# A change to a kernel

A Trainium2 kernel in raw Bass. Each change is traced through the code before it is run; then its result is given, and at the end why.

## The inputs

From the reference program:

~~~python
D_MODEL = 1024
BATCH = 1
SEQ = 512
DEPTH = 1
CHUNK = 64
Q_BLOCK = 128
EPS = 1e-6
H_M = 4
W_M = D_MODEL // 2
DH_M = W_M // H_M
CONV_K = 4
H_F = 8
W_F = D_MODEL // 2
DH_F = W_F // H_F
D_FF = (8 * D_MODEL + 3 * 256 - 1) // (3 * 256) * 256
IN_SIZES = (W_M, W_M, W_M, W_M, H_M, H_M, W_F, W_F, W_F, H_F, D_MODEL, D_MODEL)
N_IN = sum(IN_SIZES)
MF_OFF = 4 * W_M + H_M
FF_OFF = 4 * W_M + 2 * H_M + 3 * W_F
kernel_name = "hybrid_mlstm_fox_block"
_drawn_inputs = setup_inputs
def setup_inputs(seed: int = 0) -> dict:
    key = jax.random.key(seed)
    ks = jax.random.split(key, 16)
    def dense(k, shape, fan_in):
        return jax.random.normal(k, shape, jnp.float32) * fan_in ** -0.5
    def gain(k, shape):
        return 1.0 + 0.02 * jax.random.normal(k, shape, jnp.float32)
    x = jax.random.normal(ks[0], (BATCH, SEQ, D_MODEL), jnp.float32)
    norm1_g = gain(ks[1], (DEPTH, D_MODEL))
    w_in = dense(ks[2], (DEPTH, D_MODEL, N_IN), D_MODEL)
    b_in = 0.02 * jax.random.normal(ks[3], (DEPTH, N_IN), jnp.float32)
    b_in = b_in.at[:, MF_OFF:MF_OFF + H_M].add(jnp.linspace(3.0, 6.0, H_M))
    b_in = b_in.at[:, FF_OFF:FF_OFF + H_F].add(jnp.linspace(2.0, 6.0, H_F))
    conv_w = dense(ks[4], (DEPTH, CONV_K, 2 * W_M), CONV_K)
    conv_b = 0.02 * jax.random.normal(ks[5], (DEPTH, 2 * W_M), jnp.float32)
    mlstm_norm_g = gain(ks[6], (DEPTH, W_M))
    w_br_mlstm = dense(ks[7], (DEPTH, W_M, D_MODEL), W_M)
    w_br_fox = dense(ks[8], (DEPTH, W_F, D_MODEL), W_F)
    w_out = dense(ks[9], (DEPTH, D_MODEL, D_MODEL), D_MODEL)
    norm2_g = gain(ks[10], (DEPTH, D_MODEL))
    w_gate = dense(ks[11], (DEPTH, D_MODEL, D_FF), D_MODEL)
    w_up = dense(ks[12], (DEPTH, D_MODEL, D_FF), D_MODEL)
    w_down = dense(ks[13], (DEPTH, D_FF, D_MODEL), D_FF)
    norm_f_g = gain(ks[14], (D_MODEL,))
    return {"x": x, "norm1_g": norm1_g, "w_in": w_in, "b_in": b_in,
            "conv_w": conv_w, "conv_b": conv_b, "mlstm_norm_g": mlstm_norm_g,
            "w_br_mlstm": w_br_mlstm, "w_br_fox": w_br_fox, "w_out": w_out,
            "norm2_g": norm2_g, "w_gate": w_gate, "w_up": w_up, "w_down": w_down,
            "norm_f_g": norm_f_g}
def setup_inputs(seed=0):
    import zlib
    import numpy as np
    out = dict(_drawn_inputs(seed))
    spreads = {}
    factors = {'norm1_g': 4.34,
     'conv_b': 52.859,
     'mlstm_norm_g': 8.0,
     'norm2_g': 4.102,
     'norm_f_g': 8.235}
    for name, (base, spread) in spreads.items():
        noise = np.random.default_rng([zlib.crc32(name.encode()), seed]).standard_normal(out[name].shape)
        drawn = base * np.exp(spread * noise) if base else spread * noise
        out[name] = jnp.asarray(drawn.astype(out[name].dtype))
    for name, factor in factors.items():
        out[name] = (out[name] * factor).astype(out[name].dtype)
    return out
~~~

## The kernel

This version passes the check below. Parts that the changes do not touch are left out, as marked.

~~~python
import numpy as np
import concourse.bass as bass
from concourse import mybir
from contextlib import ExitStack
F32 = mybir.dt.float32
F32R = mybir.dt.float32r
BF16 = mybir.dt.bfloat16
ACT = mybir.ActivationFunctionType
ALU = mybir.AluOpType
AX = mybir.AxisListType
P = 128
D = 1024
SEQ = 512
ROWS = SEQ // P
KD = D // P
HALF = D // 2
H_M, H_F = 4, 8
W_M = W_F = D // 2
DH_M, DH_F = W_M // H_M, W_F // H_F
KB = W_M // P
CONV_K = 4
D_FF = 2816
F_BLOCKS = D_FF // P
EPS = 1e-6
LANES = H_M + H_F
# ... lines 26 to 37 left out
RING = 4
STAGES = 2
AHEAD = 2
GRAN = 1024
def block_kernel(nc, x, norm1_g, w_in, b_in, conv_w, conv_b, mlstm_norm_g, w_br_mlstm,
# ... lines 43 to 46 left out
    w_g, w_u, w_d = w_gate[0], w_up[0], w_down[0]
# ... lines 48 to 50 left out
    slots, granules = [], []
    def slot(views, loads):
        for view in views:
            granules.append((len(slots), view))
        slots.append((len(granules), loads))
    def whole(n):
        return lambda st: st.rearrange("p (k c) -> p k c", k=n)
    def column_slot(w, col):
        src = w[:, col:col + 2 * P].rearrange("(k p) c -> p k c", p=P)
        views = [lambda st, j=j: whole(KD)(st)[:, :, j * P:(j + 1) * P] for j in range(2)]
        if not slots:
            half = KD // 2
            slot(views, [(lambda st, n=n: views[0](st)[:, n * half:(n + 1) * half, :], src[:, n * half:(n + 1) * half, 0:P])
                         for n in range(2)] + [(views[1], src[:, :, P:2 * P])])
        else:
            slot(views, [(whole(KD), src)])
    def row_slot(w, block, col):
        src = w[block * P:(block + 4) * P, col:col + HALF].rearrange("(k p) c -> p k c", p=P)
        slot([lambda st, j=j: whole(4)(st)[:, 2 * j:2 * j + 2, :] for j in range(2)],
             [(whole(4), src)])
# ... lines 71 to 77 left out
    G_GATE = len(granules)
# ... lines 79 to 89 left out
    for i in range(4):
        column_slot(w_in, C_FQK + 2 * P * i)
    G_MO = len(granules)
    for i in range(2):
        column_slot(w_in, C_MO + 2 * P * i)
    G_BR = len(granules)
    for i in range(4):
        column_slot(w_in, C_GM + 2 * P * i)
        column_slot(w_in, C_GF + 2 * P * i)
        slot([lambda st, j=j: whole(KD)(st)[:, :, j * P:(j + 1) * P] for j in range(2)],
             [(lambda st, n=n: whole(KD)(st)[:, n * KB:(n + 1) * KB, :],
               w[:, 2 * P * i:2 * P * (i + 1)].rearrange("(k p) c -> p k c", p=P))
              for n, w in enumerate((w_bm, w_bf))])
    G_OUT = len(granules)
    S_OUT = len(slots)
    for half in range(2):
# ... lines 106 to 114 stand in the diff
    for i in range(0, 2 * D_GRAN, 2):
        slot([lambda st, j=j: whole(4)(st)[:, 2 * j:2 * j + 2, :] for j in range(2)],
             [(lambda st, j=j: whole(4)(st)[:, 2 * j:2 * j + 2, :],
               w_d[f * P:(f + 2) * P, half * HALF:(half + 1) * HALF]
               .rearrange("(k p) c -> p k c", p=P))
              for j, (half, f) in enumerate(down[i:i + 2])])
    N_GRAN = len(granules)
    ctx = ExitStack()
    with ctx:
        base = (nc.sbuf_base + 31) // 32 * 32
        def at(name, shape, dtype, offset):
            return nc.alloc_sbuf_tensor_at(name, shape, dtype, offset=base + offset)
        K = 1024
# ... lines 128 to 132 left out
        B = A + 16896
        hT_hi = at("hT_hi", [P, KD, SEQ], F32R, B)
        hT_lo = at("hT_lo", [P, KD, SEQ], F32R, B + 16 * K)
        C = B + 32 * K
        stage = [at(f"stage{i}", [P, 2 * GRAN], F32, C + 8 * K * i) for i in range(STAGES)]
        C += 8 * K * STAGES
        w_hi = [at(f"w_hi{i}", [P, GRAN], F32R, C + 8 * K * i) for i in range(RING)]
        w_lo = [at(f"w_lo{i}", [P, GRAN], F32R, C + 8 * K * i + 4 * K) for i in range(RING)]
        G = C + 8 * K * RING
# ... lines 142 to 144 left out
        W = G + 8 * K
        work = [at(f"work{i}", [P, SEQ], F32, W + 2 * K * i) for i in range(6)]
        square_out = at("square_out", [P, D], F32, W + 8 * K)
        pT = at("pT", [P, 2, SEQ], F32, W)
        R = W + 12 * K
# ... lines 150 to 163 left out
        z_pad = at("z_pad", [P, CONV_K - 1 + SEQ], F32, R + 64 * K)
        gain_row = at("gain_row", [P, HALF], F32, R + 32 * K)
        N_E = sum(SEQ - P * j for j in range(ROWS))
        decay = [at(f"decay{i}", [P, N_E], F32, R + 56 * K + 5 * K * i) for i in range(2)]
        rows_both = at("rows_both", [P, 10 * P], F32R, R + 72 * K)
        m_both = at("m_both", [P, SEQ], F32R, R + 77 * K)
        m_rows = work[0]
        probs = [at(f"probs{i}", [P, SEQ], F32, R + 80 * K + 2 * K * i) for i in range(4)]
        mo_half_tanh = at("mo_half_tanh", [P, SEQ], F32, R + 70 * K)
        stab_masked = [at(f"stab_masked{i}", [P, SEQ], F32, R + 82 * K + 2 * K * i) for i in range(2)]
        vec_raw = at("vec_raw", [N_VEC, P], F32, R + 82 * K)
        upper = at("upper", [P, P], F32, R + 86 * K)
        ones = at("ones", [P, P], F32, R + 86 * K + 512)
        mixT_hi = at("mixT_hi", [P, KD, SEQ], F32R, R)
# ... lines 178 to 185 stand in the diff
            n = int(np.prod(shape[1:])) * (2 if dtype == BF16 else 4)
            t = at(name, shape, dtype, small_at[0])
            small_at[0] += (n + 31) // 32 * 32
            assert base + small_at[0] <= nc.sbuf_usable_end, small_at[0]
            return t
        ident = small("ident", [P, P])
        ident_b = small("ident_b", [P, P], BF16)
# ... lines 193 to 203 left out
        before = small("before", [P, ROWS, H_M])
# ... lines 205 to 218 left out
        psum = [ctx.enter_context(nc.psum_tensor(f"bank{i}", [P, 512], F32)) for i in range(8)]
        def sem(name):
            return ctx.enter_context(nc.semaphore(name))
        x_in = [sem(f"x_in{r}") for r in range(ROWS)]
        gain1_in, vec_in, gbias_in, vbias_in = (sem(n) for n in ("gain1_in", "vec_in", "gbias_in", "vbias_in"))
        first_in = [sem(f"first_in{n}") for n in range(2)]
        first_hi, first_lo = sem("first_hi"), sem("first_lo")
        gained, last_half = sem("gained"), sem("last_half")
        gain_spread = sem("gain_spread")
        gain2_in, gain3_in, xagain_in = sem("gain2_in"), sem("gain3_in"), sem("xagain_in")
        stage_in = [sem(f"stage_in{i}") for i in range(STAGES)]
        hi_split, lo_split, used = sem("hi_split"), sem("lo_split"), sem("granule_used")
        consts = sem("consts")
        vec_T, vec_ready = sem("vec_T"), sem("vec_ready")
        norm = [{n: sem(f"{n}_{i}") for n in ("squared", "summed", "rstd_ready", "xn_ready", "xn_T",
                                              "hT_hi_ready", "hT_lo_ready")} for i in range(3)]
        z_padded, conv_tap, conv_tanh, qk_ready = (sem(n) for n in ("z_padded", "conv_tap", "conv_tanh", "qk_ready"))
        v_ready, v_ones = sem("v_ready"), sem("v_ones")
        qk_hi_ready, qk_lo_ready = sem("qk_hi_ready"), sem("qk_lo_ready")
        fq_ready, fk_ready, mo_tanh, o_ready = (sem(n) for n in ("fq_ready", "fk_ready", "mo_tanh", "o_ready"))
        gate_rows_ready, gates_T, gates_ready = sem("gate_rows_ready"), sem("gates_T"), sem("gates_ready")
        gate_abs, gate_exp, gate_ln, log_f_ready = (sem(n) for n in ("gate_abs", "gate_exp", "gate_ln", "log_f_ready"))
        cum_done, frame_step, frame_T = sem("cum_done"), sem("frame_step"), sem("frame_T")
        rows_hi_ready, rows_lo_ready, rows_low_half = sem("rows_hi_ready"), sem("rows_lo_ready"), sem("rows_low_half")
        before_copied, m_scan, m_hi_ready, m_lo_ready = (sem(n) for n in ("before_copied", "m_scan", "m_hi_ready", "m_lo_ready"))
        m_columns, m_step, floor_ready = (sem(n) for n in ("m_columns", "m_step", "floor_ready"))
        m_spread, s_m, decay_exp, m_masked, weighted = (sem(n) for n in ("m_spread", "s_m", "decay_exp", "m_masked", "weighted"))
        num_m, den_step, h_m, h_squared, h_mean, h_rstd, y_m = (sem(n) for n in ("num_m", "den_step", "h_m", "h_squared", "h_mean", "h_rstd", "y_m"))
        y_mT, y_m32, ymT_hi_ready, ymT_lo_ready = (sem(n) for n in ("y_mT", "y_m32", "ymT_hi_ready", "ymT_lo_ready"))
        logits, fox_max, fox_exp, fox_norm, fox_T, fox_pv = (sem(n) for n in ("logits", "fox_max", "fox_exp", "fox_norm", "fox_T", "fox_pv"))
        fox_PT = [sem("fox_PT_high"), sem("fox_PT_low")]
        yfT_hi_ready, yfT_lo_ready = sem("yfT_hi_ready"), sem("yfT_lo_ready")
# ... lines 251 to 256 stand in the diff
            return i * (i + 1) // 2 + j
        def decay_at(j):
            return sum(SEQ - P * n for n in range(j))
        def wait_stage(eng, g):
            s = granules[g][0]
# ... lines 262 to 272 stand in the diff
        def half_keys(tile, q, low):
            blocks = tile[:, :, 0:(q + 1) * P].rearrange("p h (j t) -> p h j t", t=P)
            return blocks[:, :, :, low * HALF_ARRAY:(low + 1) * HALF_ARRAY]
        def half_rows(bank, q):
            return bank[:, 0:2 * (q + 1) * HALF_ARRAY].rearrange("p (h j t) -> p h j t", h=2, t=HALF_ARRAY)
        def normed(hT, bank, i, r, half):
            if i == 1:
                lo = r * P + half * HALF_ARRAY
                return (hT[:, :, lo:lo + HALF_ARRAY], psum[bank][:, :].rearrange("p (k c) -> p k c", k=KD))
            return (hT[:, 4 * half:4 * half + 4, r * P:(r + 1) * P], psum[bank][:, :].rearrange("p (k c) -> p k c", k=4))
        @block.sync
        def _(sp):
            def load_slot(s):
                for n, (view, src) in enumerate(slots[s][1]):
                    landed = first_in[n] if s == 0 and n < 2 else stage_in[s % STAGES]
                    sp.dma_start(view(stage[s % STAGES][:, :]), src).then_inc(landed, 16)
# ... lines 289 to 328 left out
        def _(pool):
# ... lines 330 to 389 left out
            for i in range(H_M + 1):
# ... lines 391 to 397 left out
                if i < H_M:
# ... lines 399 to 402 left out
                    pool.tensor_tensor(work[2][:, :], work[h % 2][:, :], work[h % 2][:, :],
                                       ALU.mult).then_inc(h_squared, 1)
# ... lines 405 to 408 left out
        def _(act):
            def square(i, src, r, halves):
                for half in halves:
# ... lines 412 to 414 left out
                    act.activation(square_out[:, 0:HALF], src[:, r, half * HALF:(half + 1) * HALF], ACT.Square,
                                   scale=D ** -0.5, accum_out=square_sum[:, r, half:half + 1]).then_inc(norm[i]["squared"], 1)
                    count_squares[i] += 1
            count_squares = [0, 0, 0]
            def take_hT_hi(i, r, halves=(0, 1)):
                for half in halves:
                    act.wait_ge(norm[i]["xn_T"], 2 * r + half + 1)
                    bank = norm_bank(i, r, half)
                    hi, rows = normed(hT_hi, bank, i, r, half)
                    act.activation(hi, rows, ACT.Copy).then_inc(norm[i]["hT_hi_ready"], 1)
# ... lines 425 to 434 stand in the diff
            def square_row(r):
                act.wait_ge(x_in[r], 16)
                if r:
                    act.wait_ge(norm[0]["squared"], r)
                act.activation(square_out[:, :], x_nat[:, r, :], ACT.Square, scale=D ** -0.5,
                               accum_out=square_sum[:, r, 0:1]).then_inc(norm[0]["squared"], 1)
# ... lines 441 to 443 left out
            for n, done in enumerate((first_hi, hi_split)):
                k = slice(n * KD // 2, (n + 1) * KD // 2)
                act.wait_ge(first_in[n], 16)
                act.activation(ring(w_hi, 0)[:, k, :], staged(0)[:, k, :], ACT.Copy).then_inc(done, 1)
# ... lines 448 to 583 left out
            for c in range(4):
                for n in range(6):
# ... lines 586 to 589 left out
                    act.wait_ge(used, g + 1)
# ... lines 591 to 593 left out
                    else:
                        b = 2 * c + n - 4
                        act.wait_ge(mix_step, 3 * b + 3)
                        act.activation(mixT_hi[:, b, :], mix_sum[b % 2][:, :], ACT.Copy, scale=0.5).then_inc(mix_hi_ready, 1)
            for n in range(6):
                split_hi(G_OUT + AHEAD + n)
# ... lines 600 to 602 left out
            for r in range(ROWS):
                if r == ROWS - 1:
                    for n in range(2):
                        split_hi(G_FFN + n)
                act.wait_ge(x1_ready, ROWS + r + 1)
                square(1, x1, r, (1,))
                if r >= 1:
# ... lines 610 to 634 stand in the diff
                        square(2, x1, r, (0,))
            for n in range(AHEAD):
                split_hi(N_GRAN - AHEAD + n)
            for r in range(ROWS):
                act.wait_ge(x2_ready, ROWS + r + 1)
                square(2, x1, r, (1,))
            act.wait_ge(gained, 2)
            act.wait_ge(norm[2]["rstd_ready"], ROWS)
            act.activation(x1[:, ROWS - 1, HALF:D], work[1][:, :], ACT.Copy,
                           scale=rstd[:, ROWS - 1:ROWS]).then_inc(last_half, 1)
        @block.vector
        def _(dve):
            def mean_of_squares(i, r, n_squares):
                dve.wait_ge(norm[i]["squared"], n_squares)
                dve.scalar_tensor_tensor(out=mean_sq[:, r:r + 1], in0=square_sum[:, r, 0:1], scalar=EPS,
                                         in1=square_sum[:, r, 1:2], op0=ALU.add, op1=ALU.add).then_inc(norm[i]["summed"], 1)
            def normalise(i, src, r, gain, dst):
                dve.wait_ge(norm[i]["rstd_ready"], r + 1)
                dve.scalar_tensor_tensor(out=dst, in0=src[:, r, :], scalar=rstd[:, r:r + 1], in1=gain[:, :],
                                         op0=ALU.mult, op1=ALU.mult).then_inc(norm[i]["xn_ready"], 1)
            def take_hT_lo(i, r, halves=(0, 1)):
                for half in halves:
                    dve.wait_ge(norm[i]["hT_hi_ready"], lo_count(i, r, half))
                    bank = norm_bank(i, r, half)
                    hi, rows = normed(hT_hi, bank, i, r, half)
                    lo, _ = normed(hT_lo, bank, i, r, half)
                    dve.tensor_tensor(lo, rows, hi.bitcast(F32), ALU.subtract).then_inc(norm[i]["hT_lo_ready"], 1)
            def split_lo(g):
                if g >= N_GRAN:
                    return
                dve.wait_ge(hi_split, g + 1)
                if g == 1:
                    dve.wait_ge(lo_split, 1)
                if g == G_GATE:
                    n = LANES + H_M
# ... lines 670 to 676 stand in the diff
                if r >= 2:
                    dve.wait_ge(norm[0]["xn_T"], 2 * (r - 1))
                for half in range(2):
                    cols = slice(half * HALF, (half + 1) * HALF)
                    dve.wait_ge(gain_spread, half + 1)
                    dve.scalar_tensor_tensor(out=xn[r % 2][:, cols], in0=x_nat[:, r, cols], scalar=rstd[:, r:r + 1],
                                             in1=psum[GAIN_BANKS[half]][:, :], op0=ALU.mult,
                                             op1=ALU.mult).then_inc(norm[0]["xn_ready"], 1)
# ... lines 685 to 689 left out
            split_lo(1)
# ... lines 691 to 698 left out
            dve.tensor_scalar(vec_half[:, :], psum[0][:, 0:N_VEC], 0.5, None, ALU.mult).then_inc(vec_ready, 1)
# ... lines 700 to 705 left out
            for g in range(G_MO):
# ... lines 707 to 745 left out
                if g == G_MV:
# ... lines 747 to 750 left out
                    def step(ins):
# ... lines 752 to 966 left out
            for c in range(4):
                for n in range(6):
                    if c or n >= 4:
                        split_lo(G_BR + 6 * c + n + AHEAD)
                    if n >= 4:
# ... lines 972 to 988 left out
                        dve.scalar_tensor_tensor(out=mixT_lo[:, b, :], in0=s[:, :], scalar=0.5,
                                                 in1=mixT_hi[:, b, :].bitcast(F32), op0=ALU.mult,
                                                 op1=ALU.subtract).then_inc(mix_lo_ready, 1)
            for n in range(6):
                if n == 4:
                    dve.wait_ge(used, G_OUT + 4)
                    dve.wait_ge(xagain_in, 16)
                split_lo(G_OUT + AHEAD + n)
            for r in range(ROWS):
                dve.tensor_tensor(x1[:, r, 0:HALF], x1[:, r, 0:HALF], psum[4 + r][:, :], ALU.add).then_inc(x1_ready, 1)
            dve.wait_ge(gain2_in, 16)
            for r in range(ROWS):
                if r == ROWS - 1:
                    for n in range(2):
                        split_lo(G_FFN + n)
                    dve.wait_ge(used, G_OUT + 8)
                else:
                    dve.wait_ge(row_out, r + 1)
                dve.tensor_tensor(x1[:, r, HALF:D], x1[:, r, HALF:D], psum[r][:, :], ALU.add).then_inc(x1_ready, 1)
                mean_of_squares(1, r, ROWS + r + 1)
                if r == ROWS - 1:
                    take_hT_lo(1, r - 1)
                if r >= 2:
                    dve.wait_ge(norm[1]["xn_T"], 2 * (r - 1))
                normalise(1, x1, r, gain_b, xn2[r % 2][:, :])
                if 1 <= r < ROWS - 1:
# ... lines 1015 to 1044 stand in the diff
                    for r in range(ROWS):
                        dve.tensor_tensor(x1[:, r, 0:HALF], x1[:, r, 0:HALF], psum[4 + r][:, :], ALU.add).then_inc(x2_ready, 1)
            for n in range(AHEAD):
                split_lo(N_GRAN - AHEAD + n)
            dve.wait_ge(gain3_in, 16)
            for r in range(ROWS - 1):
                dve.wait_ge(row_down, r + 1)
                dve.tensor_tensor(x1[:, r, HALF:D], x1[:, r, HALF:D], psum[r][:, :], ALU.add).then_inc(x2_ready, 1)
# ... lines 1053 to 1055 left out
            dve.tensor_tensor(work[0][:, :], x1[:, r, 0:HALF], gain_a[:, 0:HALF], ALU.mult).then_inc(gained, 1)
            dve.wait_ge(used, N_GRAN)
            dve.tensor_tensor(x1[:, r, HALF:D], x1[:, r, HALF:D], psum[r][:, :], ALU.add).then_inc(x2_ready, 1)
            dve.wait_ge(x2_ready, 2 * ROWS)
            dve.tensor_tensor(work[1][:, :], x1[:, r, HALF:D], gain_a[:, HALF:D], ALU.mult).then_inc(gained, 1)
# ... lines 1061 to 1063 left out
            dve.tensor_scalar(x1[:, r, 0:HALF], work[0][:, :], rstd[:, r:r + 1], None, ALU.mult).then_inc(norm[2]["xn_ready"], 1)
        @block.tensor
        def _(pe):
            freed = {}
            def take(bank, by):
                if bank in freed:
                    pe.wait_ge(*freed[bank])
                freed[bank] = by
            def three(o, a_hi, a_lo, b_hi, b_lo, first, last):
                pe.matmul(o, a_hi, b_hi, start=first, stop=False)
                pe.matmul(o, a_hi, b_lo, start=False, stop=False)
                return pe.matmul(o, a_lo, b_hi, start=False, stop=last)
# ... lines 1076 to 1089 left out
            def transpose_rows(i, tiles):
                def one(r):
                    if i:
                        pe.wait_ge(norm[i]["xn_ready"], r + 1)
                    for half in range(2):
                        if i == 0:
                            pe.wait_ge(norm[0]["xn_ready"], 2 * r + half + 1)
                        bank = norm_bank(i, r, half)
                        take(bank, (norm[i]["hT_lo_ready"], lo_count(i, r, half)))
                        for k in range(4):
                            c = (4 * half + k) * P
                            last = pe.transpose(psum[bank][:, k * P:(k + 1) * P], tiles[r % 2][:, c:c + P], ident[:, :])
                        last.then_inc(norm[i]["xn_T"], 1)
                return one
            def columns(g, bank, by, src_hi, src_lo, k0=0, n=KD, last_of_granule=True, times=slice(0, SEQ), halves_of=None):
                if times.start == 0:
                    take(bank, by)
                wh, wl = ring(w_hi, g), ring(w_lo, g)
                if g == G_GATE:
                    if halves_of is not None:
                        pe.wait_ge(norm[halves_of]["hT_lo_ready"], 4)
                    for k in range(n):
                        pe.matmul(psum[bank][:, times], wh[:, k, :], src_hi[:, k, times], start=k == 0, stop=False)
                        last = pe.matmul(psum[bank][:, times], wh[:, k, :], src_lo[:, k, times], start=False,
# ... lines 1114 to 1117 left out
                for k in range(n):
# ... lines 1119 to 1122 left out
                    last = three(psum[bank][:, times], wh[:, k0 + k, :], wl[:, k0 + k, :], src_hi[:, k, times],
# ... lines 1124 to 1126 left out
            def z_columns(g, bank, by):
                pe.wait_ge(lo_split, g + 1)
                columns(g, bank, by, hT_hi, hT_lo)
            def z_first_rows(i, g, bank, by):
                pe.wait_ge(*((lo_split, g + 1) if g else (first_lo, 1)))
                pe.wait_ge(norm[i]["hT_lo_ready"], 4 if i else 2)
                columns(g, bank, by, hT_hi, hT_lo, last_of_granule=False, times=slice(0, SEQ // 2),
                        halves_of=None if i else 0)
            def z_last_rows(i, g, bank):
                pe.wait_ge(norm[i]["hT_lo_ready"], 2 * ROWS)
                columns(g, bank, None, hT_hi, hT_lo, times=slice(SEQ // 2, SEQ))
            def row_product(g, bank, r, src_hi, src_lo, k0, first, last):
                wh, wl = ring(w_hi, g), ring(w_lo, g)
# ... lines 1140 to 1159 left out
            first = [(0, qk_bank(0), (z_padded, 1)), (1, qk_bank(1), (z_padded, 2)), (G_GATE, 1, (gate_rows_ready, 2))]
# ... lines 1161 to 1171 left out
            for g, b in qk_block.items():
# ... lines 1173 to 1176 left out
                if b == 1:
                    pe.wait_ge(gate_rows_ready, 2)
                    take(1, (frame_step, FRAME_STEPS))
                    for j in range(ROWS):
                        last = pe.transpose(psum[1][:, 16 * j:16 * j + 16], gate_rows[0:16, j * P:(j + 1) * P], ident[0:16, 0:16])
# ... lines 1182 to 1187 left out
            def keys_as_rows():
                pe.wait_ge(frame_step, FRAME_STEPS)
                for n, (a, z) in enumerate(ROW_CHUNKS):
# ... lines 1191 to 1195 left out
                    for m in range(a, z):
                        q = next(i for i in range(ROWS) if pair(i, i) >= m)
                        last = pe.transpose(psum[5 + n][0:LANES, (m - a) * P:(m - a + 1) * P],
                                            frame[:, ROWS * q + m - pair(q, 0), :], ident[:, :])
                    last.then_inc(frame_T, 1)
            def stabiliser_columns():
                pe.wait_ge(m_scan, ROWS)
                take(M_COLUMNS_BANK, (m_step, 1))
                for q in range(ROWS):
                    last = pe.matmul(psum[M_COLUMNS_BANK][:, q * H_M:(q + 1) * H_M], m_rows[0:H_M, q * P:(q + 1) * P],
                                     ident[0:H_M, 0:H_M], start=True, stop=True)
                last.then_inc(m_columns, 1)
            for n, g0 in enumerate((G_MV, G_FV)):
                for d in range(4):
                    pe.wait_ge(lo_split, g0 + d + 1)
                    for r in range(ROWS):
                        if d == 0:
                            take(V_BANKS[n][r], (v_ready, ROWS * n + r + 1))
                        last = row_product(g0 + d, V_BANKS[n][r], r, hT_hi, hT_lo, 2 * d, d == 0, d == 3)
# ... lines 1215 to 1221 left out
            def mlstm_scores(h):
# ... lines 1223 to 1228 left out
                for j in range(ROWS):
# ... lines 1230 to 1232 left out
                    rows, times = slice(j * P, (j + 1) * P), slice(j * P, SEQ)
                    three(psum[4 + min(j, 2)][:, o:o + SEQ - j * P], k_hi[:, h, rows], k_lo[:, h, rows],
                          q_hi[:, h, times], q_lo[:, h, times], True, True).then_inc(s_m, 1)
            def mlstm_values(h):
# ... lines 1237 to 1239 left out
                for q in range(ROWS):
# ... lines 1241 to 1243 left out
                    for j in range(q + 1):
                        o = decay_at(j) + (q - j) * P
                        last = pe.matmul(psum[q // 2][:, (q % 2) * (DH_M + 1):(q % 2 + 1) * (DH_M + 1)],
# ... lines 1247 to 1249 left out
            def mlstm_transpose(h):
                pe.wait_ge(y_m, h + 1)
                take(head_T_bank(h), (y_m32, h + 1))
                for q in range(ROWS):
                    last = pe.transpose(psum[head_T_bank(h)][:, q * P:(q + 1) * P], work[3][:, q * P:(q + 1) * P], ident[:, :])
# ... lines 1255 to 1292 left out
            def fox_values(v):
# ... lines 1294 to 1300 left out
                for j in range(q + 1):
                    for h2 in range(2):
                        c = (2 * hp + h2) * DH_F
                        last = pe.matmul(psum[FOX_Y][h2 * DH_F:(h2 + 1) * DH_F, q * P:(q + 1) * P],
# ... lines 1305 to 1307 left out
            def mo_columns(b, k0, k1):
# ... lines 1309 to 1312 left out
                for k in range(k0, k1):
                    last = three(psum[3][:, :], ring(w_hi, g)[:, k, :], ring(w_lo, g)[:, k, :], hT_hi[:, k, :],
# ... lines 1315 to 1328 left out
            def gate_piece(i):
# ... lines 1330 to 1334 left out
                last = three(psum[7][:, :], ring(w_hi, g)[:, k, :], ring(w_lo, g)[:, k, :], hT_hi[:, k, :], hT_lo[:, k, :],
# ... lines 1336 to 1353 left out
            for c in range(4):
# ... lines 1355 to 1359 left out
                for j in range(2):
                    g, b = G_BR + 6 * c + 4 + j, 2 * c + j
                    pe.wait_ge(lo_split, g + 1)
# ... lines 1363 to 1368 left out
            for d in range(4):
                pe.wait_ge(lo_split, G_OUT + d + 1)
                pe.wait_ge(mix_lo_ready, 2 * d + 2)
                for r in range(ROWS):
                    last = row_product(G_OUT + d, 4 + r, r, mixT_hi, mixT_lo, 2 * d, d == 0, d == 3)
                last.then_inc(used, 1)
            one = transpose_halves(xn2)
            for r in range(ROWS):
                take(r, (x1_ready, ROWS + r + 1))
                for d in range(4):
                    if r == 0:
                        pe.wait_ge(lo_split, G_OUT + 4 + d + 1)
                    last = row_product(G_OUT + 4 + d, r, r, mixT_hi, mixT_lo, 2 * d, d == 0, d == 3)
                    if r == ROWS - 1:
                        last.then_inc(used, 1)
                if r < ROWS - 1:
# ... lines 1385 to 1401 stand in the diff
                    take(bank0 + r, (x2_ready, ROWS * half + r + 1))
                n_shared = D_GRAN - half * RING
                for d in range(n_shared):
                    g = G_DOWN + half * D_GRAN + d
                    pe.wait_ge(lo_split, g + 1)
                    pe.wait_ge(aT_lo_ready, 2 * d + 2)
                    for r in range(ROWS):
                        last = row_product(g, bank0 + r, r, aT_hi, aT_lo, 2 * d, d == 0, d == D_GRAN - 1)
                    last.then_inc(used, 1)
            for r in range(ROWS):
                for d in range(D_GRAN - RING, D_GRAN):
                    g = G_DOWN + D_GRAN + d
                    if r == 0:
                        pe.wait_ge(lo_split, g + 1)
                    last = row_product(g, r, r, aT_hi, aT_lo, 2 * d, False, d == D_GRAN - 1)
                    if r == ROWS - 1:
                        last.then_inc(used, 1)
                if r < ROWS - 1:
                    last.then_inc(row_down, 1)
# ... lines 1421 to 1423 left out
N_CONSTS = 20
N_FIRST_CONSTS = 4
FRAME_STEPS = 10
WARM_UP = (6, 2, 2)
GAIN_BANKS = (6, 7)
ROW_CHUNKS = ((0, 3), (3, 6), (6, 10))
BEFORE_AT = 3 * P
# ... lines 1431 to 1436 stand in the diff
GATE_BANKS = (6, 4, 5, 7)
YM_BANKS, YF_BANKS = (2, 3), (0, 1)
V_BANKS = ((2, 3, 0, 4), (5, 6, 7, 1))
def norm_bank(i, r, half):
    return 2 * r + half if i == 0 else 4 + (2 * r + half) % 4
def lo_count(i, r, half):
    return 2 * half + r + 1 if i == 0 and r < 2 else 2 * r + half + 1
# ... lines 1444 to 1456 left out
def kernel(**inputs):
# ... lines 1458 to 1461 left out
    for name in _INS:
        a = np.ascontiguousarray(inputs[name])
        arrays[f"in_{name}"] = a
        args.append(nc.dram_tensor(f"in_{name}", a.shape, mybir.dt.from_np(a.dtype), kind="ExternalInput").ap())
# ... lines 1466 to 1469 left out
~~~

## The check

Each version is built for the chip and then run in the instruction-level simulator with its race detector on. The run must end, and the outputs must be finite and agree with the reference within bounds. A version can fail by a data race, a semaphore race, a deadlock, NaN or inf, wrong values, a read of memory that it has not written, or a refusal by the build. The simulator fills memory that was never written with NaN and refuses most reads of bytes that still belong to an earlier tile.

## Change 1, to the kernel above

~~~diff
--- before.py
+++ after.py
@@ -106,9 +106,18 @@
         for i in range(2):
             row_slot(w_o, 4 * i, half * HALF)
     G_FFN = len(granules)
+    ffn_first, combos = [], {}
     for i in range(F_BLOCKS // 2):
+        ffn_first.append(len(granules))
         column_slot(w_g, 2 * P * i)
-        column_slot(w_u, 2 * P * i)
+        if i in SEVEN:
+            g = len(granules)
+            combos[g + 1], combos[g + 2] = 0, 1
+            src = w_u[:, 2 * P * i:2 * P * (i + 1)].rearrange("(k p) c -> p k c", p=P)
+            slot([lambda st: whole(KD)(st)[:, :, 0:P], None, None, lambda st: whole(KD)(st)[:, KD // 2:, P:2 * P]],
+                 [(whole(KD), src)])
+        else:
+            column_slot(w_u, 2 * P * i)
     G_DOWN = len(granules)
     D_GRAN = F_BLOCKS // 2
     down = [(half, 2 * d) for half in range(2) for d in range(D_GRAN)]
@@ -178,8 +187,16 @@
         mixT_lo = at("mixT_lo", [P, KD, SEQ], F32R, R + 16 * K)
         mix_sum = [at(f"mix_sum{i}", [P, SEQ], F32, R + 72 * K + 2 * K * i) for i in range(2)]
         xn2 = [at(f"xn2{i}", [P, D], F32, R + 40 * K + 4 * K * i) for i in range(2)]
-        aT_hi = at("aT_hi", [P, F_BLOCKS, SEQ], F32R, R)
-        aT_lo = at("aT_lo", [P, F_BLOCKS, SEQ], F32R, R + 44 * K)
+        aT = at("aT", [P, F_BLOCKS, SEQ], F32, R)
+        aT_lo = at("aT_lo", [P, F_BLOCKS, SEQ], F32R, R)
+        aT_hi = at("aT_hi", [P, F_BLOCKS, SEQ], F32R, R + 44 * K)
+        t_hi = [at(f"t_hi{i}", [P, KD // 2, SEQ // 2], F32R, R + 44 * K + 8 * K * i) for i in range(4)]
+        t_lo = [at(f"t_lo{i}", [P, KD // 2, SEQ // 2], F32R, R + 48 * K + 8 * K * i) for i in range(4)]
+        t_sum = [at(f"t_sum{i}", [P, KD // 2, SEQ // 2], F32, R + 76 * K + 4 * K * i) for i in range(3)]
+        parts = at("parts", [P, 4, SEQ // 2], F32, R + 84 * K)
+        quarters = at("quarters", [P, 4, SEQ // 2], F32, W + 8 * K)
+        y_pair = at("y_pair", [P, 2, SEQ], F32, W + 4 * K)
+        s_sum = [at(f"s_sum{i}", [P, KD, P], F32, R + 76 * K + 4 * K * i) for i in range(2)]
         S = R + 88 * K
         small_at = [S]
         def small(name, shape, dtype=F32):
@@ -251,6 +268,8 @@
         gate_tanh, mix_step, mix_hi_ready, mix_lo_ready = (sem(n) for n in ("gate_tanh", "mix_step", "mix_hi_ready", "mix_lo_ready"))
         row_out, x1_ready = sem("row_out"), sem("x1_ready")
         ffn_tanh, ffn_step, aT_hi_ready, aT_lo_ready = (sem(n) for n in ("ffn_tanh", "ffn_step", "aT_hi_ready", "aT_lo_ready"))
+        t_step, t_hi_ready, t_lo_ready, s_step = (sem(n) for n in ("t_step", "t_hi_ready", "t_lo_ready", "s_step"))
+        kept, up_step = sem("kept"), sem("up_step")
         row_down, x2_ready, stored = sem("row_down"), sem("x2_ready"), sem("stored")
         block = ctx.enter_context(nc.Block())
         def pair(i, j):
@@ -262,11 +281,23 @@
             n = sum(len(slots[i][1]) for i in range(s % STAGES, s + 1, STAGES))
             eng.wait_ge(stage_in[s % STAGES], 16 * (n - 2 if s % STAGES == 0 else n))
         def staged(g):
+            if g in combos:
+                return s_sum[combos[g]][:, :, :]
             s, view = granules[g]
             return view(stage[s % STAGES][:, :])
         def ring(tiles, g):
             n = granules_shape(g)
             return tiles[g % RING][:, :].rearrange("p (k c) -> p k c", k=n)
+        def ring_part(tiles, g):
+            if g >= 3 and g - 1 in combos and g not in combos:
+                return ring(tiles, g)[:, KD // 2:, :]
+            return ring(tiles, g)
+        def ffn_pair(g):
+            return max(p for p, first in enumerate(ffn_first) if first <= g)
+        def ffn_ahead(g):
+            return g + AHEAD + 1 if g + AHEAD + 1 < G_DOWN + AHEAD else N_GRAN
+        low_k, high_k = slice(0, KD // 2), slice(KD // 2, KD)
+        low_t, high_t = slice(0, SEQ // 2), slice(SEQ // 2, SEQ)
         def granules_shape(g):
             rows = (G_MV <= g < G_FQK) or (G_OUT <= g < G_FFN) or g >= G_DOWN
             return 2 if rows else KD
@@ -425,10 +456,14 @@
             def split_hi(g):
                 if g >= N_GRAN:
                     return
-                wait_stage(act, g)
+                if g in combos:
+                    i = SEVEN.index(ffn_pair(g))
+                    act.wait_ge(s_step, 4 * i + 2 + 2 * combos[g])
+                else:
+                    wait_stage(act, g)
                 if g >= RING:
                     act.wait_ge(used, g - RING + 1)
-                act.activation(ring(w_hi, g), staged(g), ACT.Copy).then_inc(hi_split, 1)
+                act.activation(ring_part(w_hi, g), staged(g), ACT.Copy).then_inc(hi_split, 1)
             for half in range(2):
                 act.dma_start(gain_row[half * HALF_ARRAY:half * HALF_ARRAY + 1, :],
                               norm1_g[half * HALF:(half + 1) * HALF].rearrange("(a n) -> a n", a=1)).then_inc(gain1_in, 16)
@@ -610,25 +645,51 @@
                     take_hT_hi(1, r - 1)
             split_hi(G_FFN + 2)
             take_hT_hi(1, ROWS - 1)
+            def ffn_tanh_of(p, n):
+                act.wait_ge(used, ffn_first[p] + n + 1)
+                if p >= 1:
+                    act.wait_ge(ffn_step, 4 * (p - 1) + n + 1)
+                else:
+                    act.wait_ge(mix_lo_ready, 8)
+                act.activation(work[n][:, :], psum[4 * (p % 2) + n][:, :], ACT.Tanh, scale=0.5).then_inc(ffn_tanh, 1)
+            def take_t_hi(m, n_steps):
+                act.wait_ge(t_step, n_steps)
+                act.activation(t_hi[m][:, :, :], t_sum[T_HOME[m]][:, :, :], ACT.Copy).then_inc(t_hi_ready, 1)
+            def take_aT_hi(f):
+                act.wait_ge(ffn_step, 4 * (f // 2) + 3 + f % 2)
+                act.activation(aT_hi[:, f, :], aT[:, f, :], ACT.Copy).then_inc(aT_hi_ready, 1)
             for p in range(F_BLOCKS // 2):
-                for n in range(4):
-                    g = G_FFN + 4 * p + n
-                    if g + AHEAD >= G_FFN + N_FIRST:
-                        split_hi(g + AHEAD)
-                    act.wait_ge(used, g + 1)
-                    if n < 2:
-                        f = 2 * p + n
-                        if p >= 1:
-                            act.wait_ge(ffn_step, 2 * (f - 2) + 1)
-                        else:
-                            act.wait_ge(mix_lo_ready, 8)
-                        act.activation(work[n][:, :], psum[4 * (p % 2) + n][:, :], ACT.Tanh, scale=0.5).then_inc(ffn_tanh, 1)
-                    else:
-                        f = 2 * p + n - 2
-                        act.wait_ge(ffn_step, 2 * f + 2)
-                        act.activation(aT_hi[:, f, :], work[2 + n - 2][:, :], ACT.Copy).then_inc(aT_hi_ready, 1)
+                g = ffn_first[p]
+                for n in range(2):
+                    split_hi(ffn_ahead(g + n))
+                    if p == F_BLOCKS // 2 - 1:
+                        act.wait_ge(used, g)
+                        for m in range(3):
+                            take_aT_hi(3 * n + m)
+                    ffn_tanh_of(p, n)
+                    if (p, n) in T_HI_AT:
+                        take_t_hi(*T_HI_AT[p, n])
+                if p in SEVEN:
+                    i = SEVEN.index(p)
+                    split_hi(ffn_ahead(g + 2))
+                    act.wait_ge(used, g + 3)
+                    if i >= 1:
+                        act.wait_ge(up_step, UP_STEPS * (i - 1) + 2)
+                    act.activation(parts[:, 0, :], psum[3][:, low_t], ACT.Copy).then_inc(kept, 1)
+                    for n in range(3, 6):
+                        split_hi(ffn_ahead(g + n))
+                else:
+                    for n in range(2, 4):
+                        split_hi(ffn_ahead(g + n))
+                        if p == F_BLOCKS // 2 - 1:
+                            for m in range(3):
+                                take_aT_hi(3 * n + m)
+                        if (p, n) in T_HI_AT:
+                            take_t_hi(*T_HI_AT[p, n])
             for n in range(2 * D_GRAN - RING):
                 split_hi(G_DOWN + n + AHEAD)
+                for f in range(SPLIT_F + 2 * n, min(SPLIT_F + 2 * n + 2, F_BLOCKS)):
+                    take_aT_hi(f)
                 if n == D_GRAN + 1:
                     for r in range(ROWS):
                         act.wait_ge(x2_ready, r + 1)
@@ -670,7 +731,7 @@
                     dve.tensor_tensor(ring(w_hi, g)[:, :, LO:LO + n], staged(g)[:, :, 0:n],
                                       ring(w_hi, g)[:, :, 0:n].bitcast(F32), ALU.subtract).then_inc(lo_split, 1)
                     return
-                dve.tensor_tensor(ring(w_lo, g), staged(g), ring(w_hi, g).bitcast(F32),
+                dve.tensor_tensor(ring_part(w_lo, g), staged(g), ring_part(w_hi, g).bitcast(F32),
                                   ALU.subtract).then_inc(lo_split, 1)
             def norm_rows(r):
                 dve.wait_ge(norm[0]["rstd_ready"], r + 1)
@@ -1015,30 +1076,112 @@
                     take_hT_lo(1, r - 1)
             split_lo(G_FFN + 2)
             take_hT_lo(1, ROWS - 1)
+            def gated(p, j):
+                dve.wait_ge(ffn_tanh, 2 * p + j + 1)
+                if p >= 1:
+                    dve.wait_ge(ffn_step, 4 * p)
+                dve.scalar_tensor_tensor(out=y_pair[:, j, :], in0=work[j][:, :], scalar=1.0,
+                                         in1=psum[4 * (p % 2) + j][:, :], op0=ALU.add,
+                                         op1=ALU.mult).then_inc(ffn_step, 1)
+            def times_up(p, j):
+                dve.wait_ge(ffn_step, 4 * p + 2)
+                dve.scalar_tensor_tensor(out=aT[:, 2 * p + j, :], in0=y_pair[:, j, :], scalar=0.5,
+                                         in1=psum[4 * (p % 2) + 2 + j][:, :], op0=ALU.mult,
+                                         op1=ALU.mult).then_inc(ffn_step, 1)
+            def up_sums(i, step):
+                bank5, bank7 = (psum[b][:, :].rearrange("p (n t) -> p n t", n=2) for b in (6, 7))
+                out, a, b = ((quarters[:, 0, :], psum[2][:, low_t], parts[:, 0, :]),
+                             (parts[:, 1, :], psum[2][:, high_t], parts[:, 0, :]),
+                             (parts[:, 2:4, :], bank5, parts[:, 1:2, :].to_broadcast([P, 2, SEQ // 2])),
+                             (quarters[:, 3, :], psum[6][:, low_t], parts[:, 3, :]),
+                             (quarters[:, 1:3, :], bank7, parts[:, 2:4, :]))[step]
+                if step in (2, 3):
+                    dve.wait_ge(up_step, UP_STEPS * i + step)
+                dve.tensor_tensor(out, a, b, ALU.add).then_inc(up_step, 1)
+            def times_quarters(p, i):
+                dve.wait_ge(up_step, UP_STEPS * (i + 1))
+                dve.scalar_tensor_tensor(out=aT[:, 2 * p:2 * p + 2, :], in0=y_pair[:, :, :], scalar=0.5,
+                                         in1=quarters[:, :, :].rearrange("p (j n) t -> p j (n t)", j=2),
+                                         op0=ALU.mult, op1=ALU.mult).then_inc(ffn_step, 2)
+            def token_sums(step):
+                b12, b21, b22 = ((low_k, high_t), (high_k, low_t), (high_k, high_t))
+                out, a, b, op = ((0, (hT_hi, b22), (hT_lo, b22), ALU.add),
+                                 (1, (hT_hi, b12), (hT_lo, b12), ALU.add),
+                                 (2, 0, 1, ALU.subtract),
+                                 (1, 1, (hT_hi, (low_k, low_t)), ALU.subtract),
+                                 (1, 1, (hT_lo, (low_k, low_t)), ALU.subtract),
+                                 (0, 0, 1, ALU.subtract),
+                                 (2, (hT_hi, b21), 0, ALU.subtract),
+                                 (2, 2, (hT_lo, b21), ALU.add))[step]
+                def tile(a):
+                    return t_sum[a][:, :, :] if a in (0, 1, 2) else a[0][:, a[1][0], a[1][1]].bitcast(F32)
+                dve.wait_ge(*((t_step, step) if step else (norm[1]["hT_lo_ready"], 2 * ROWS)))
+                dve.tensor_tensor(t_sum[out][:, :, :], tile(a), tile(b), op).then_inc(t_step, 1)
+            def take_t_lo(m, count):
+                dve.wait_ge(t_hi_ready, count)
+                dve.tensor_tensor(t_lo[m][:, :, :], t_sum[T_HOME[m]][:, :, :], t_hi[m][:, :, :].bitcast(F32),
+                                  ALU.subtract).then_inc(t_lo_ready, 1)
+            def weight_sums(p):
+                i, g = SEVEN.index(p), ffn_first[p] + 2
+                dve.wait_ge(hi_split, g + 1)
+                st = whole(KD)(stage[granules[g][0] % STAGES][:, :])
+                a11, a12 = st[:, low_k, 0:P], st[:, high_k, 0:P]
+                a21, a22 = st[:, low_k, P:2 * P], st[:, high_k, P:2 * P]
+                s2, s1 = (s_sum[0][:, k, :] for k in (low_k, high_k))
+                s3, s4 = (s_sum[1][:, k, :] for k in (low_k, high_k))
+                dve.tensor_tensor(s1, a21, a22, ALU.add).then_inc(s_step, 1)
+                dve.wait_ge(s_step, 4 * i + 1)
+                dve.tensor_tensor(s2, s1, a11, ALU.subtract).then_inc(s_step, 1)
+                dve.tensor_tensor(s3, a11, a21, ALU.subtract).then_inc(s_step, 1)
+                dve.wait_ge(s_step, 4 * i + 2)
+                dve.tensor_tensor(s4, a12, s2, ALU.subtract).then_inc(s_step, 1)
+            def take_aT_lo(f):
+                dve.wait_ge(aT_hi_ready, f + 1)
+                dve.tensor_tensor(aT_lo[:, f, :], aT[:, f, :], aT_hi[:, f, :].bitcast(F32),
+                                  ALU.subtract).then_inc(aT_lo_ready, 1)
             for p in range(F_BLOCKS // 2):
-                for n in range(4):
-                    g = G_FFN + 4 * p + n
-                    if g + AHEAD >= G_FFN + N_FIRST:
-                        split_lo(g + AHEAD)
-                    if n >= 2:
-                        j, f = n - 2, 2 * p + n - 2
-                        y = work[2 + j]
-                        dve.wait_ge(used, g + 1)
-                        dve.wait_ge(ffn_tanh, f + 1)
-                        if f >= 2:
-                            dve.wait_ge(aT_lo_ready, f - 1)
-                        dve.scalar_tensor_tensor(out=y[:, :], in0=work[j][:, :], scalar=1.0,
-                                                 in1=psum[4 * (p % 2) + j][:, :], op0=ALU.add,
-                                                 op1=ALU.mult).then_inc(ffn_step, 1)
-                        dve.wait_ge(ffn_step, 2 * f + 1)
-                        dve.scalar_tensor_tensor(out=y[:, :], in0=y[:, :], scalar=0.5,
-                                                 in1=psum[4 * (p % 2) + n][:, :], op0=ALU.mult,
-                                                 op1=ALU.mult).then_inc(ffn_step, 1)
-                        dve.wait_ge(aT_hi_ready, f + 1)
-                        dve.tensor_tensor(aT_lo[:, f, :], y[:, :], aT_hi[:, f, :].bitcast(F32),
-                                          ALU.subtract).then_inc(aT_lo_ready, 1)
+                g = ffn_first[p]
+                if p in SEVEN:
+                    i = SEVEN.index(p)
+                    weight_sums(p)
+                    split_lo(ffn_ahead(g))
+                    split_lo(ffn_ahead(g + 1))
+                    gated(p, 0)
+                    gated(p, 1)
+                    split_lo(ffn_ahead(g + 2))
+                    split_lo(ffn_ahead(g + 3))
+                    dve.wait_ge(used, g + 4)
+                    dve.wait_ge(kept, i + 1)
+                    up_sums(i, 0)
+                    up_sums(i, 1)
+                    split_lo(ffn_ahead(g + 4))
+                    dve.wait_ge(used, g + 5)
+                    up_sums(i, 2)
+                    up_sums(i, 3)
+                    dve.wait_ge(used, g + 6)
+                    up_sums(i, 4)
+                    times_quarters(p, i)
+                    split_lo(ffn_ahead(g + 5))
+                else:
+                    for n in range(4):
+                        split_lo(ffn_ahead(g + n))
+                        if n == 2:
+                            gated(p, 0)
+                            gated(p, 1)
+                        if p == F_BLOCKS // 2 - 1:
+                            for m in range(3):
+                                take_aT_lo(3 * n + m)
+                        for step in T_STEPS_AT.get((p, n), ()):
+                            token_sums(step)
+                        if (p, n) in T_LO_AT:
+                            take_t_lo(*T_LO_AT[p, n])
+                        if n >= 2:
+                            dve.wait_ge(used, g + n + 1)
+                            times_up(p, n - 2)
             for n in range(2 * D_GRAN - RING):
                 split_lo(G_DOWN + n + AHEAD)
+                for f in range(SPLIT_F + 2 * n, min(SPLIT_F + 2 * n + 2, F_BLOCKS)):
+                    take_aT_lo(f)
                 if n == D_GRAN - 1:
                     dve.wait_ge(used, G_DOWN + D_GRAN)
                     dve.wait_ge(norm[1]["xn_ready"], ROWS)
@@ -1385,17 +1528,49 @@
                     last.then_inc(row_out, 1)
                 if r >= 1:
                     one(r - 1)
-            def ffn_bank(n):
-                p, i = n // 4, n % 4
-                return 4 * (p % 2) + i, (ffn_step, 2 * (2 * p + i % 2) + 1 + i // 2)
+            def ffn_bank(p, n):
+                return 4 * (p % 2) + n, (ffn_step, 4 * p + n + 1)
+            def seventh(bank, times, g, k0, b_hi, b_lo, done=None):
+                wh, wl = ring(w_hi, g), ring(w_lo, g)
+                for k in range(KD // 2):
+                    last = three(psum[bank][:, times], wh[:, k0 + k, :], wl[:, k0 + k, :], b_hi[:, k, :], b_lo[:, k, :],
+                                 k == 0, k == KD // 2 - 1)
+                if done is not None:
+                    last.then_inc(done, 1)
+            def up_in_seven(p):
+                i, g = SEVEN.index(p), ffn_first[p] + 2
+                h = {(m, n): (hT_hi[:, k, t], hT_lo[:, k, t]) for m, k in enumerate((low_k, high_k))
+                     for n, t in enumerate((low_t, high_t))}
+                t = [(t_hi[m][:, :, :], t_lo[m][:, :, :]) for m in range(4)]
+                half = KD // 2
+                take(3, (kept, i + 1))
+                take(2, (up_step, UP_STEPS * i + 2))
+                take(6, (up_step, UP_STEPS * i + 4))
+                take(7, (up_step, UP_STEPS * i + 5))
+                pe.wait_ge(lo_split, g + 1)
+                seventh(3, low_t, g, 0, *h[0, 0])
+                seventh(2, low_t, g, half, *h[1, 0], used)
+                pe.wait_ge(lo_split, g + 2)
+                if i == 0:
+                    pe.wait_ge(t_lo_ready, 4)
+                seventh(2, high_t, g + 1, 0, *t[1])
+                seventh(6, low_t, g + 1, half, *t[0], used)
+                pe.wait_ge(lo_split, g + 3)
+                seventh(6, high_t, g + 2, 0, *t[2])
+                seventh(7, low_t, g + 2, half, *h[1, 1], used)
+                pe.wait_ge(lo_split, g + 4)
+                seventh(7, high_t, g + 3, half, *t[3], used)
             for n in range(N_FIRST):
-                z_first_rows(1, G_FFN + n, *ffn_bank(n))
+                z_first_rows(1, G_FFN + n, *ffn_bank(0, n))
                 if n == 1:
                     one(ROWS - 1)
             for n in range(N_FIRST):
-                z_last_rows(1, G_FFN + n, ffn_bank(n)[0])
-            for n in range(N_FIRST, G_DOWN - G_FFN):
-                z_columns(G_FFN + n, *ffn_bank(n))
+                z_last_rows(1, G_FFN + n, ffn_bank(0, n)[0])
+            for p in range(F_BLOCKS // 2):
+                for n in range(N_FIRST if p == 0 else 0, 2 if p in SEVEN else 4):
+                    z_columns(ffn_first[p] + n, *ffn_bank(p, n))
+                if p in SEVEN:
+                    up_in_seven(p)
             for half in range(2):
                 bank0 = 4 - 4 * half
                 for r in range(ROWS):
@@ -1431,6 +1606,13 @@
 M_COLUMNS_BANK = 4
 N_FIRST = 3
 FOX_Y = 0
+SEVEN = range(2, 10)
+SPLIT_F = 12
+UP_STEPS = 5
+T_HOME = (1, 0, 2, 2)
+T_STEPS_AT = {(0, 0): (0, 1), (0, 1): (2,), (0, 2): (3,), (0, 3): (4,), (1, 0): (5,), (1, 1): (6,), (1, 2): (7,)}
+T_HI_AT = {(0, 2): (2, 3), (1, 0): (0, 5), (1, 1): (1, 6), (1, 2): (3, 8)}
+T_LO_AT = {(0, 3): (2, 1), (1, 0): (0, 2), (1, 1): (1, 3), (1, 3): (3, 4)}
 SPLIT_AT = (1, 2, 6, 10)
 TANH_AT = (2, 6, 10)
 FILL = (3, 2) + (2,) * 6 + (2, 2, 1, 2, 2, 1, 1, 1)
~~~

### Trace

1. Hunks in order.
- Slots: for `i in SEVEN` the up weights become one slot with four granules, two with view `None`; `ffn_first` and `combos` are new.
- SBUF: `aT`/`aT_lo` alias at R, `aT_hi` moves to R+44K. `t_hi`, `t_lo` lie at 44..76K, `t_sum` at 76..88K, `s_sum` at 76..84K, `parts` at 84..88K, `y_pair` at W+4K, `quarters` at W+8K.
- Six semaphores: `t_step`, `t_hi_ready`, `t_lo_ready`, `s_step`, `kept`, `up_step`.
- Helpers `staged`, `ring_part`, `ffn_ahead`.
- ACT: `split_hi`, tanh, `take_t_hi`, `take_aT_hi`, the copy into `parts`.
- DVE: `ring_part` in `split_lo`; sums, gating, late lo splits.
- PE: banks 3, 2, 6, 7 in `up_in_seven`.
- Constants.

2. Granule arithmetic. Pairs 0, 1 and 10 have 4 granules, pairs 2..9 have 6: G_DOWN = G_FFN+60. In pair p with first = F, the gate is F, F+1; F+2 is the whole column half 0:P; F+3 and F+4 are in `combos`; F+5 is `[:, KD//2:, P:2*P]`. For F+5, g-1 is in combos and g is not, so `ring_part` gives [P,4,128], matching the view. The unwritten half of that slot is never read: `seventh(7, high_t, g + 3, half, ...)` starts at k=4. This closes.

3. Is the algebra right? s1=A21+A22, s2=s1-A11, s3=A11-A21, s4=A12-s2. Tokens: t0=B22, t1=B12, t2=B22-B12 (T3); t1 loses B11 hi and lo (T1); t0-t1 gives T2; t2 becomes B21-T2, which is -T4. `T_HOME = (1, 0, 2, 2)` names them T1, T2, T3, -T4.
Products: bank 3 low A11·B11; bank 2 low A12·B21, high s2·T2; bank 6 low s1·T1, high s3·T3; bank 7 low s4·B22, high A22·(-T4).
Sums: quarters0 = P2+P1; parts1 = P6+P1; parts2 = P5+parts1, parts3 = P7+parts1; quarters3 = P5+parts3; quarters1 = P3+parts2, quarters2 = -A22·T4+parts3. These are Winograd's C11, C22, C12, C21, and `"p (j n) t -> p j (n t)"` places them correctly.

4. Does a second start in bank 2, 6 or 7 destroy the low half? The Trainium skill's PSUM page says that `first_mm` clears bits, not data, over the bank. Each low group has ended before the high group starts, so its data remains. No half is accumulated afterwards.

5. PSUM sharing. ACT reads bank 3 after used F+3, while PE continues in bank 2 (done), then 2 high and 6. DVE reads bank 2 after F+4, whose increment follows 6 low; bank 6 after F+5, which follows 7 low; bank 7 after F+6. PE retakes 3 on `kept`, 2 on 5i+2, 6 on 5i+4, 7 on 5i+5. At i=0 the old owners are ffn_step 4, 3, 7, 8. At p=10 banks 2 and 3 wait for up_step 37 and kept 8. The down phase takes banks 4..7 on 37, 38 (ffn_step) and 39, 40 (up_step). No engine pair meets in a bank.

6. Ahead-by-three splitting. `G_FFN`..+2 were split earlier; `ffn_ahead` starts at +3. Near the end G_DOWN-2 gives G_DOWN+1, G_DOWN-1 gives N_GRAN, and the down loop starts at G_DOWN+2: each granule is split once. Granule g+3 reuses the slot of g-1 and waits used ≥ g. This is a RING of 4, with no wait on the granule being used.

7. `weight_sums`, p=2, F=G_FFN+8. DVE waits hi_split ≥ F+3, done by ACT at p=1, n=3, which waited for the stage. s_step reaches 1, 2, 3, 4; ACT's F+3 needs 2 and F+4 needs 4: both halves of each tile are then present. At p=9 (i=7) the targets are 30 and 32. Overwriting s_sum next pair follows hi_split past both combos, and DVE's own lo reads precede it. The stage is read only before F+5's `lo_split`. The SP wait that reloads the stage is left out; if it counts the slot's last granule through `granules`, four views are covered.

8. Token tiles. t_hi(2) waits 3, and t_sum2 is next written at step 6, after DVE's `take_t_lo(2, 1)` waited for ACT's copy. T1 is final at 5, T2 at 6, -T4 at 8; the ACT waits are 5, 6, 8. lo counts 1, 2, 3, 4 match ACT order. PE waits `t_lo_ready` 4 at i=0.
t_hi[0] lies on xn2[1]; step 0 waits hT_lo_ready 8, past the last transpose.

9. Could ACT's first write of parts0 hit t_sum2 while DVE's `take_t_lo(3, 4)` reads it? lo_split F+3 comes before that read at (1,3), so lo_split F+3 alone does not order it. But ACT first ran `split_hi` of F+3, whose `s_step` wait is met only by sums queued behind that read on DVE, and the skill calls the VectorE queue strict FIFO. It closes.

10. `times_quarters` reads y_pair with no wait on ffn_step 4p+2. Stale read? It waits up_step 5(i+1), raised by DVE instructions that follow both gated writes, with `up_sums` between; completion of those covers them. In `up_sums`, steps 2 and 3 wait for 5i+2 and 5i+3, and step 4 inherits parts 2:4. Rewriting y_pair and quarters is held by `dve.wait_ge(ffn_step, 4 * p)`. parts0 is rewritten after up_step 5(i-1)+2.

11. aT_hi. Blocks 0..11 cover 44..68K and come after `act.wait_ge(used, g)` at p=10, so all t reads are over. Blocks 12..15 cover 68..76K. Blocks 16..21 fall on s_sum and parts; their waits, ffn_step 35 to 44, follow DVE's pair 8 to 10 work. For f=16 (wait 35, met by 36), s_sum0 of pair 9 would be at risk on that wait alone, but ACT by then has finished p=10, including tanh with ffn_step ≥ 37 and 38, which DVE raises after `split_lo` of F+3 and F+4 of pair 9. parts at f=20 waits 43. The in-place subtract writes its own input addresses after aT_hi_ready. PE waits aT_lo_ready 2d+2; 22 come by n=4.

12. Deadlock. In pair p: DVE weight sums release ACT F+3, F+4; DVE gated waits for tanh, which needs only gate granules split the pair before. DVE's split of F+6 needs ACT past `kept`, which needs used F+3, already splittable. The next up slot needs the stage freed by lo_split F+6 count, reached before DVE waits used F+4. In pair 10, ACT's aT_hi precedes tanh and depends only on finished pairs. No cycle.

13. Operands. Each DVE sum has at most one PSUM input; SBUF pairs start at partition 0. `to_broadcast` on the size-1 middle dim gives [P,2,256]. `then_inc(ffn_step, 2)`: the overview page names compute increments of 1, and the Bass text says they can be 1. Whether 2 is refused does not follow from it; the count arithmetic needs 2. New tiles stay under R+88K, so `S` is unmoved.

14. Weighing: the riskiest new access is the overlay of t_sum, s_sum, parts and aT_hi at R+76..88K, closed by the `s_step` and `ffn_step` waits. Remaining doubt is the unseen SP reload wait and the increment of 2. The forecast is a pass.

Verdict before the run: it passes the check (chance of passing: 80 in 100).

### Result

The version passed the check. It also gave the right result on a Trainium2 chip.

## Why change 1 passed

A near version read memory that it had not written, or went out of bounds:

~~~text
RuntimeError: Attempt to read data for sbuf tensor y_pair_129 (id: 86) accessed memory that's potentially conflicting with
  - work2_70 (line 135, 
~~~

From that version to this one:

~~~diff
--- before.py
+++ after.py
@@ -1079,10 +1079,12 @@
             def gated(p, j):
                 dve.wait_ge(ffn_tanh, 2 * p + j + 1)
-                dve.scalar_tensor_tensor(out=work[2 + j][:, :], in0=work[j][:, :], scalar=1.0,
+                if p >= 1:
+                    dve.wait_ge(ffn_step, 4 * p)
+                dve.scalar_tensor_tensor(out=y_pair[:, j, :], in0=work[j][:, :], scalar=1.0,
                                          in1=psum[4 * (p % 2) + j][:, :], op0=ALU.add,
                                          op1=ALU.mult).then_inc(ffn_step, 1)
             def times_up(p, j):
                 dve.wait_ge(ffn_step, 4 * p + 2)
-                dve.scalar_tensor_tensor(out=aT[:, 2 * p + j, :], in0=work[2 + j][:, :], scalar=0.5,
+                dve.scalar_tensor_tensor(out=aT[:, 2 * p + j, :], in0=y_pair[:, j, :], scalar=0.5,
                                          in1=psum[4 * (p % 2) + 2 + j][:, :], op0=ALU.mult,
                                          op1=ALU.mult).then_inc(ffn_step, 1)
~~~

The easiest place to break is `y_pair`, at W+4K: 4 KiB on the same bytes as `work[2]` and `work[3]`. `times_quarters` reads `in0=y_pair[:, :, :]`, so the producer must write under that name. Here `gated` does so with `out=y_pair[:, j, :]`, and `times_up` reads the same name.

In the near version `gated` wrote `work[2 + j][:, :]` while `times_quarters`, outside the printed difference, read `y_pair`. The message names exactly that read, `y_pair_129`, conflicting with `work2_70`. The first such read is in pair 2, the first in `SEVEN`. The rule comes from the check and this message: bytes belong to the tensor that wrote them, and most reads through another overlapping tensor are refused.

The same hunk adds `dve.wait_ge(ffn_step, 4 * p)`, so pair p rewrites `y_pair` only after the previous pair's four counts, `times_quarters` adding 2 of them in the pairs of `SEVEN`. The near version's message says nothing about that wait; a run lacking only it was not run.

The arithmetic also holds: the seven products and the sums give C11, C12, C21 and C22, and the banks are retaken on `kept` and `up_step`.

The trace in hindsight. The forecast was right. Step 10 came closest to deciding it: it quoted `dve.wait_ge(ffn_step, 4 * p)` and ordered the `y_pair` read. It asked only about timing and did not ask under which name those bytes are written, the fault the near version shows.

Step 12 is false in "needs only gate granules": `ffn_tanh_of` also waits `act.wait_ge(ffn_step, 4 * (p - 1) + n + 1)`, which the previous pair meets. Its "ACT's aT_hi precedes tanh" holds only in part: in pair 10 blocks 0 to 2 precede the first tanh and 3 to 5 the second, while blocks 6 to 11 follow both; they still read only finished pairs, so no cycle arises.

The counts recomputed hold: 60 granules, waits 30 and 32 at i=7, 37 and kept 8 at p=10, 35 to 44 for blocks 16 to 21.

Step 7 rested on the left-out SP reload wait, and step 13 left `then_inc(ffn_step, 2)` open; the pass settles both for this kernel.

To carry over. When a change adds a tensor over the bytes of older tensors, check for each read that the producer writes under the reader's tensor name, as well as that the write is ordered before the read.
